# A change to a kernel

A Trainium2 kernel in raw Bass. Each change is traced through the code before it is run; then its result is given, and at the end why.

## The inputs

From the reference program:

~~~python
D_MODEL = 1024
BATCH = 1
SEQ = 256
DEPTH = 2
GRID_W = 64
N_HEADS = 16
N_KV_HEADS = 4
HEAD_DIM = D_MODEL // N_HEADS
GROUP = N_HEADS // N_KV_HEADS
Q_BLOCK = 128
ROPE_THETA = 10000.0
ATTN_QKV = N_HEADS * HEAD_DIM + 2 * N_KV_HEADS * HEAD_DIM
GLA_HEADS = 4
GLA_DK = D_MODEL // 2 // GLA_HEADS
GLA_DV = D_MODEL // GLA_HEADS
GLA_QK = GLA_HEADS * GLA_DK
GLA_V = GLA_HEADS * GLA_DV
GATE_RANK = 16
GATE_TAU = 16.0
GLA_CHUNK = 64
GLA_IN = 2 * GLA_QK + 2 * GLA_V + 2 * GATE_RANK
D_FF = 4 * D_MODEL
N_MIXERS = 2
N_ATTN = (DEPTH + 1) // 2
N_GLA = DEPTH // 2
EPS = 1e-6
N_ATTN_HEADS = 8
ATTN_HEAD_DIM = 64
ATTN_WIDTH = N_ATTN_HEADS * ATTN_HEAD_DIM
MOBA_BLOCK = 256
MOBA_TOPK = 3
Q_CHUNK = 16
CONV_WIDTH = 512
CONV_K = 3
N_BRANCH = 2
SPLIT_SIZES = (ATTN_WIDTH, ATTN_WIDTH, ATTN_WIDTH, CONV_WIDTH, CONV_WIDTH, CONV_WIDTH, D_MODEL, D_MODEL)
IN_COLS = sum(SPLIT_SIZES)
SPLIT_POINTS = tuple(int(s) for s in np.cumsum(SPLIT_SIZES)[:-1])
PEER_HEADS = 8
def setup_inputs(seed=0):
    out = dict(first_inputs(seed))
    for name, value in second_inputs(seed + 1).items():
        if name != "x":
            out[name + "_2"] = value
    return out
def setup_inputs(seed=0):
    import zlib
    import numpy as np
    out = dict(_drawn_inputs(seed))
    spreads = {}
    factors = {'attn_q_norm': 3.731, 'attn_k_norm': 3.43, 'norm2_g_2': 2.878, 'final_g_2': 2.91}
    for name, (base, spread) in spreads.items():
        noise = np.random.default_rng([zlib.crc32(name.encode()), seed]).standard_normal(out[name].shape)
        drawn = base * np.exp(spread * noise) if base else spread * noise
        out[name] = __import__('jax').numpy.asarray(drawn.astype(out[name].dtype))
    for name, factor in factors.items():
        out[name] = (out[name] * factor).astype(out[name].dtype)
    return out
~~~

## The kernel

This version passes the check below. Parts that the changes do not touch are left out, as marked.

~~~python
import math
from contextlib import ExitStack, contextmanager
import numpy as np
import concourse.bass as bass
from concourse import mybir
ALU = mybir.AluOpType
ACT = mybir.ActivationFunctionType
AX = mybir.AxisListType
F32 = mybir.dt.float32
F32R = mybir.dt.float32r
U32 = mybir.dt.uint32
P = 128
D = 1024
S = 256
T = S // P
KC = D // P
HALF = 512
EPS = 1e-6
SLOTS = 4
# ... lines 20 to 25 stand in the diff
N_CHUNKS = S // CHUNK
D_FF = 4 * D
LAYERS = 2
MH = 8
CONV_K = 3
ADA = 6 * D
PH, NKEYS, DKEY, TOPK = 8, 128, 128, 16
EXPERTS = NKEYS * NKEYS
STAGE_SEMS = 150
# ... lines 35 to 37 left out
SHIFT1, SCALE1, GATE1, SHIFT2, SCALE2, GATE2 = range(6)
class Chain:
    def __init__(self, eng, sem):
        self.eng, self.sem, self.n = eng, sem, 0
# ... lines 42 to 65 left out
class Stage:
    def __init__(self, nc, K, mem, name):
        K.stages += 1
        self.nc, self.K, self.mem, self.name, self.used = nc, K, mem, f"{name}{K.stages}", 0
    def sb(self, name, shape, dt=F32):
        return self.mem.enter_context(self.nc.sbuf_tensor(f"{self.name}_{name}", shape, dt))
    def ps(self, name, shape, dt=F32):
        return self.mem.enter_context(self.nc.psum_tensor(f"{self.name}_{name}", shape, dt))
# ... lines 74 to 80 left out
class Kept:
    pass
# ... lines 83 to 85 left out
        st = Stage(nc, K, mem, name)
# ... lines 87 to 90 left out
def ring_view(K, slot, k=KC):
    return K.ring[:, slot, :].rearrange("p (k n) -> p k n", k=k)
def begin_ring(nc, K):
    K.loaded = K.used = 0
    nc.all_engine_barrier(sems_to_clear=range(K.ring_in[0].num, K.ada_out.num + 1))
def start_panels(dma, K, panels, split_done=None, first=None):
    for src, k in panels:
        before = K.loaded - SLOTS
        if split_done is None:
            assert before < K.used
        elif before >= first:
            dma.wait_ge(split_done, 4 * (before - first) + 4)
        dma.dma_start(ring_view(K, K.loaded % SLOTS, k), src).then_inc(K.ring_in[K.loaded % SLOTS], 16)
        K.loaded += 1
def take_panels(K, n):
    first = K.used
    K.used += n
    return range(first, first + n)
def arrived(i):
    return 16 * (i // SLOTS + 1)
class Parts:
    def __init__(self, mem, nc, name, shape):
        self.hi, self.lo = (mem.enter_context(nc.sbuf_tensor(f"{name}_{n}", shape, F32R)) for n in ("hi", "lo"))
def rest_of(dve, out_lo, a, hi):
    return dve.tensor_tensor(out_lo, a, hi.bitcast(F32), ALU.subtract)
def three_passes(pe, out, lhs, rhs, at, to, start, stop, **more):
    pe.matmul(out, at(lhs.hi), to(rhs.hi), start=start, stop=False, **more)
    pe.matmul(out, at(lhs.hi), to(rhs.lo), start=False, stop=False, **more)
    return pe.matmul(out, at(lhs.lo), to(rhs.hi), start=False, stop=stop, **more)
# ... lines 120 to 122 left out
        loaded, made, gpsimd_own = map(st.sem, ("loaded", "made", "gpsimd_own"))
# ... lines 124 to 139 left out
def row_of(K, layer, n):
    return K.ada_dram[layer, n:n + 1, :].partition_broadcast(P)
def halves(a, n):
    t, h = n // 2, n % 2
    return a[:, 4 * h:4 * h + 4, t * P:(t + 1) * P]
def norm(nc, K, gain=None, hT=None, out=None, panels=(), there=None):
    with stage(nc, K, "norm") as st:
        xn = st.sb("xn", [P, T, D])
# ... lines 148 to 152 left out
        squared, ms_done, std_done, scaled, xn_done, turned, hi_done, loaded, stored, dve_own = map(
            st.sem, ("squared", "ms_done", "std_done", "scaled", "xn_done", "turned", "hi_done", "loaded",
                     "stored", "dve_own"))
# ... lines 156 to 212 left out
    hT, rows = memory.hT, memory.shared[:, 0, :]
    with stage(nc, K, "bridge") as st:
        xn = st.sb("xn", [P, T, D])
# ... lines 216 to 218 left out
        (squared, ms_done, std_done, x_done, scaled, xn_done, turned, hi_done, dve_own) = map(
            st.sem, ("squared", "ms_done", "std_done", "x_done", "scaled", "xn_done", "turned", "hi_done", "dve_own"))
# ... lines 221 to 289 left out
def mlp(nc, K, hT, w_in, w_out, conditions, following=(), rows=(), scale=None):
    PAIRS = D_FF // HALF
# ... lines 292 to 294 left out
    panels = take_panels(K, 2 * PAIRS)
# ... lines 296 to 298 left out
    K.loaded = panels[0] + 2 * PAIRS
# ... lines 300 to 479 left out
        self.K, self.sums, self.bank, self.xn, self.squares, self.rows, self.hT = K, sums, bank, xn, squares, rows, hT
# ... lines 481 to 574 left out
def gla(nc, K, A, memory, csum, gain, own_panels, out_panels, following):
    KINDS = ("k", "q", "v", "v", "gate", "gate")
    PANELS = len(KINDS)
    PIECES_IN = 4 * PANELS
    ALL = PIECES_IN + 8
    BUFFERS = 4
    hT, shared, keysT = memory.hT, memory.shared, memory.keysT
    panels = take_panels(K, PANELS + 2)
# ... lines 583 to 586 left out
        gate = st.sb("gate", [P, T, D])
# ... lines 588 to 594 left out
        sums = st.ps("sums", [P, 2, T, HALF])
# ... lines 596 to 608 left out
        def flat(a):
            return a[:].rearrange("p a n -> p (a n)")
# ... lines 611 to 625 left out
        def update(r, i):
            bank, column = place[r, i]
            return more[:, bank, column:column + S]
# ... lines 629 to 1040 left out
def attention(nc, K, A, memory, gain, own_panels, out_panels, following):
    PANELS, PIECES_IN, ALL, BUFFERS = 3, 12, 20, 4
    PAIRS = N_HEADS // 2
    GROUPS = ((0, 8), (1, N_KV), (0, 8))
    hT, shared, keysT = memory.hT, memory.shared, memory.keysT
    panels = take_panels(K, PANELS + 2)
# ... lines 1047 to 1060 left out
        top, shift, total, inverse = (st.sb(n, [P, 4 * PAIRS]) for n in ("top", "shift", "total", "inverse"))
        sums = st.ps("sums", [P, 2, T, HALF])
        more = st.ps("more", [P, 4, HALF])
        def flat(a):
            return a[:].rearrange("p a n -> p (a n)")
# ... lines 1066 to 1073 left out
        (scored, shift_done, exp_done, normed, turned, moved, pv_done, o_hi, o_moved, dve_own) = map(
            st.sem, ("scored", "shift_done", "exp_done", "normed", "turned", "moved", "pv_done", "o_hi", "o_moved",
                     "dve_own"))
# ... lines 1077 to 1398 left out
def block_one(nc, K, A, memory):
# ... lines 1400 to 1402 left out
    def wide(w, panels):
        return [(columns(w, n), KC) for n in panels]
    def pairs(layer, numbers):
        w_in, w_out = A.mlp_w_in[layer], A.mlp_w_out[layer]
# ... lines 1407 to 1412 left out
    hT = memory.hT
    begin_ring(nc, K)
    setup(nc, K, A, [])
    norm(nc, K, gain(0, 0), hT=hT, panels=wide(w_qkv, (0, 2)))
    attention(nc, K, A, memory, gain(1, 0), own_panels=wide(w_qkv, (1,)),
              out_panels=wide(w_o, range(2)), following=pairs(0, range(2)))
    mlp(nc, K, hT, A.mlp_w_in[0], A.mlp_w_out[0], conditions(0), following=wide(w_gla, (1, 0, 2, 3)),
        rows=[(memory.shared[:, 0, :], gain(0, 1).partition_broadcast(P))])
    norm(nc, K, hT=hT, there=memory.shared[:, 0, :])
    with nc.sbuf_tensor("csum0", [P, ADA], F32) as csum:
        gla(nc, K, A, memory, csum, gain(1, 1), own_panels=wide(w_gla, (4, 5)),
            out_panels=wide(A.gla_w_o[0], range(2)), following=pairs(1, range(2)))
    mlp(nc, K, hT, A.mlp_w_in[1], A.mlp_w_out[1], conditions(1), following=wide(A.w_in_2[0], range(SLOTS)),
        rows=[(memory.shared[:, 0, :], A.final_norm.rearrange("(a n) -> a n", a=1).partition_broadcast(P)),
              (memory.shared[:, 1, :], row_of(K, 0, SCALE1)),
              (K.mod[:, 0, :], A.norm1_g_2[0:1, :].partition_broadcast(P)),
              (K.mod[:, 1, :], row_of(K, 0, SHIFT1))],
        scale=memory.shared[:, 1, :])
    between_blocks(nc, K, A, memory)
class Tables:
    def __init__(self, st, K):
        self.K = K
# ... lines 1435 to 1437 left out
    def gpsimd(self, pool):
        own = Chain(pool, self.own_sem)
# ... lines 1440 to 1443 left out
        for own_keys in (far[:, 0:P], far[:, 2 * P:3 * P]):
            own(pool.affine_select(out=own_keys, in_=own_keys, compare_op=ALU.is_ge, fill=MASKED, base=0,
# ... lines 1446 to 1473 stand in the diff
        turn, o = rest[:, 0, 0:3 * P], rest[:, 1, 0:S]
        seen = (slice(0, P), slice(P, 3 * P))
        (hi_done, split_done, piece_used, bank_free, small_in,
         conv_done, conv_hi, conv_lo, pool_own) = map(
# ... lines 1478 to 1486 stand in the diff
        def head(a, h):
# ... lines 1488 to 1490 left out
        with nc.Block(no_gpsimd_drain=True) as block:
            @block.sync
# ... lines 1493 to 1501 stand in the diff
                start_panels(sp, K, own_panels, split_done, panels[0])
                start_panels(sp, K, following, split_done, panels[0])
# ... lines 1504 to 1519 left out
            def _(pe):
# ... lines 1521 to 1592 left out
                def merge(t, k, b):
                    if b == 0:
                        pe.wait_ge(split_done, 4 * PANELS + 4 + k + 1)
                    mm = three_passes(pe, sums[:, t, b, :], yc, w, lambda x: x[:, k, t * P:(t + 1) * P],
                                      lambda x: x[:, k % BUFFERS, b * HALF:(b + 1) * HALF],
                                      start=k == 0, stop=k == 3)
                    if k == 3:
                        mm.then_inc(merged, 1)
                def turn_back(t):
                    for b in range(2):
                        pe.wait_ge(gated, 2 * t + b + 1)
                        for k in range(4):
                            f = (4 * b + k) * P
                            mm = pe.transpose(sums[:, t, b, k * P:(k + 1) * P], gates[:, 0, t, f:f + P], K.ident[:])
                        mm.then_inc(back, 1)
# ... lines 1608 to 1618 stand in the diff
                    i, c = panels[p // 4], p % 4
                    if c == 0:
                        act.wait_ge(K.ring_in[i % SLOTS], arrived(i))
                    if p >= BUFFERS:
                        act.wait_ge(piece_used, p - BUFFERS + 1)
                    begin = 0
                    if p == 0:
                        begin = HALF
                        act.activation(w.hi[:, 0, 0:HALF], K.ring[:, i % SLOTS, 0:HALF], ACT.Copy).then_inc(half_hi, 1)
                    act.activation(w.hi[:, p % BUFFERS, begin:PIECE],
                                   K.ring[:, i % SLOTS, c * PIECE + begin:(c + 1) * PIECE],
                                   ACT.Copy).then_inc(hi_done, 1)
                def take_out(n):
# ... lines 1632 to 1637 stand in the diff
                        elif kind in turned:
                            ins = act.activation(turned[kind][:, 2 * b:2 * b + 2, :],
# ... lines 1640 to 1644 left out
                def exponentials(h):
# ... lines 1646 to 1648 left out
                    for t in range(T):
                        c = T * h + t
                        act.activation(probs[:, h % 2, seen[t]], score_of(h)[:, seen[t]], ACT.Exp, bias=shift[:, c:c + 1],
                                       scale=scale, accum_out=total[:, c:c + 1]).then_inc(exp_done, 1)
                def move(h):
                    act.wait_ge(turned_probs, h + 1)
# ... lines 1655 to 1660 stand in the diff
                for p in range(4 * PANELS + 8):
# ... lines 1662 to 1672 left out
                        hi_of(h // 2)
# ... lines 1674 to 1683 stand in the diff
                def lower(p):
                    i, c = panels[p // 4], p % 4
# ... lines 1686 to 1706 left out
                def normalise(h):
                    dve.wait_ge(exp_done, T * (h + 1))
                    c = slice(T * h, T * h + T)
                    own(dve.reciprocal(inverse[:, c], total[:, c]))
                    for t in range(T):
# ... lines 1712 to 1717 stand in the diff
                for p in range(4 * PANELS + 8):
# ... lines 1719 to 1725 left out
                        take(h // 2)
# ... lines 1727 to 1747 stand in the diff
    LAST = UNITS - 1
# ... lines 1749 to 1755 stand in the diff
    FEWER = PAIRS - 2
# ... lines 1757 to 1767 stand in the diff
        place = st.sb("place", [P, 2, 2, TOPK], U32)
        place_f = st.sb("place_f", [P, 2, 2, TOPK])
        sums, left = (st.sb(n, [P, 2, TOPK * TOPK]) for n in ("sums", "left"))
# ... lines 1771 to 1778 left out
        shift, total, inverse = (st.sb(n, [P, UNITS]) for n in ("shift", "total", "inverse"))
# ... lines 1780 to 1792 stand in the diff
            row_sources += [A.final_g_2.rearrange("(a n) -> a n", a=1)]
            row_targets += [K.mod[:, 0, :]]
# ... lines 1795 to 1799 left out
        row_parts = [slice(64 * (r // 2), 64 * (r // 2) + 1) for r in range(ROWS)]
        row_places = [keysT[row_parts[r], r % 2 * PH:(r % 2 + 1) * PH, :].rearrange("p h n -> p (h n)")
                      for r in range(ROWS)]
        SPREAD = {TOPK // GROUP * PH + 1 + 2 * r: r for r in range(ROWS)}
        first = st.ps("first", [P, 2, HALF])
        second = st.ps("second", [P, 2, HALF])
        third = st.ps("third", [P, 2, HALF])
        fourth = st.ps("fourth", [P, 2, HALF])
        made = (first, second)
        turn = (third, second)
# ... lines 1810 to 1814 left out
        def cut(t):
            return slice(t * P, (t + 1) * P)
        def scores_for(n):
# ... lines 1818 to 1828 stand in the diff
                     "gelu_done", "weight_done", "diagonal_ready", "v_used", "ones_there", "rows_there", "row_spread", "row_in",
                     "act_own", "dve_own"))
        (x_given, y_halves, last_squared, last_ms_done, last_std_done, last_there, last_turned, last_hi, last_lo,
         stored) = map(
            st.sem, ("x_given", "y_halves", "last_squared", "last_ms_done", "last_std_done", "last_there", "last_turned",
                     "last_hi", "last_lo", "stored"))
        back = (first, second)
        squares = third[:].rearrange("p b n -> p (b n)")
        def part(n):
            return slice(n * HALF, (n + 1) * HALF)
        def back_half(t, n):
            return back[t][:, n, :].rearrange("p (k n) -> p k n", k=4)
        def ring_pair(panel, n):
# ... lines 1842 to 1849 stand in the diff
            return i if i < FEWER else (i - FEWER) % PAIRS
# ... lines 1851 to 1862 left out
            return 16 * (turn_of(i) + 1)
# ... lines 1864 to 1880 stand in the diff
                if following:
# ... lines 1882 to 1893 left out
            def _(pool):
                def gather(i):
                    n, j = divmod(i, TOPK)
                    pool.indirect_dma_start(
                        pair(i), None, rows,
                        bass.IndirectOffsetOnAxis(ap=at[:, n, j:j + 1], axis=0)).then_inc(pair_in[slot_of(i)], 16)
# ... lines 1900 to 1909 stand in the diff
                pool.wait_ge(xn_done, 2 * T)
                gather(7)
                pool.wait_ge(h2_there, T)
                gather(8)
                pool.wait_ge(q_done, PH + 4)
                for i in range(9, ALL):
# ... lines 1916 to 1922 left out
                    elif i == BORROWED + 9:
                        pool.wait_ge(q_done, 2 * T * PH)
                    if i >= FEWER and i - FEWER not in (FEWER, FEWER + 1):
                        pool.wait_ge(v_used, before(i) + 1)
                    gather(i)
            @block.vector
# ... lines 1929 to 1935 stand in the diff
                def first_half(t):
                    dve.wait_ge(sq_done, 2 * t + 1)
                    dve.tensor_scalar(base[:, t:t + 1], ssq[:, 2 * t:2 * t + 1], 1.0 / D, EPS, ALU.mult,
                                      ALU.add).then_inc(base_done, 1)
                def normalise(t):
                    dve.wait_ge(std_done, t + 1)
                    own(dve.reciprocal(rstd[:, t:t + 1], std[:, t:t + 1]))
                    dve.wait_ge(x_done, 2 * t + 2)
                    for f in (0, HALF):
                        dve.scalar_tensor_tensor(
# ... lines 1946 to 1952 stand in the diff
                    dve.tensor_copy(halves(h2T, 2 * t + 1),
                                    turn[t][:, 1, :].rearrange("p (k n) -> p k n", k=4)).then_inc(dve_moved, 1)
                def experts_of(ks, width, wanted_by):
# ... lines 1956 to 1964 left out
                    places = K.places[:, 0:width].unsqueeze(1).unsqueeze(1)
# ... lines 1966 to 1972 left out
                    some = slice(max(ks.start, 1), ks.stop)
# ... lines 1974 to 1987 left out
                def choose_first_eight():
                    lo, small = slice(0, 8), left[:, 1, 0:64]
# ... lines 1990 to 2118 left out
                def weigh(g):
                    n, k = divmod(g, TOPK // GROUP)
                    some = slice(k * GROUP, (k + 1) * GROUP)
# ... lines 2122 to 2134 left out
                def give_last(n):
                    dve.wait_ge(y_halves, n + 1)
                    own(dve.tensor_tensor(added[:, part(n)], y[1][:, n, :], factor2[:, part(n)], ALU.mult))
# ... lines 2138 to 2149 stand in the diff
                normalise(0)
# ... lines 2151 to 2189 left out
            def _(act):
# ... lines 2191 to 2319 left out
                for h in range(2) if out is None else ():
# ... lines 2321 to 2337 stand in the diff
                        f = (4 * n + k) * P
                        mm = pe.transpose(turn[t][:, n, k * P:(k + 1) * P], xn[:, t, f:f + P], K.ident[:])
                    mm.then_inc(turned, 1)
                def project_step(s, some=range(KC)):
# ... lines 2342 to 2349 stand in the diff
                        if some.stop == KC:
                            pe.wait_ge(dve_moved, t + 1)
# ... lines 2352 to 2378 left out
                def turn_back(t, h, there):
                    pe.wait_ge(last_there, there)
                    for k in range(4):
                        f = (4 * h + k) * P
                        mm = pe.transpose(back[t][:, h, k * P:(k + 1) * P], last_x[:, f:f + P], K.ident[:])
                    mm.then_inc(last_turned, 1)
                def spread_row(r):
                    if r == 0:
                        pe.wait_ge(ones_there, 1)
                        pe.wait_ge(rows_there, 16 * ROWS)
                        pe.wait_ge(dots_done, TOPK * PH)
                    else:
                        pe.wait_ge(row_in, r)
                    for b in range(2):
# ... lines 2393 to 2401 stand in the diff
                project_step(1)
# ... lines 2403 to 2410 stand in the diff
                score(3)
# ... lines 2412 to 2437 left out
                for h in range(2) if out is None else ():
                    turn_back(1, h, 2 + h)
# ... lines 2440 to 2449 stand in the diff
    for l in range(LAYERS):
# ... lines 2451 to 2463 stand in the diff
    K.ada_dram = nc.dram_tensor("ada_rows", (LAYERS, 6, D), F32, kind="Internal").ap()
# ... lines 2465 to 2471 stand in the diff
        K.ada = sb("ada", [P, LAYERS, ADA // P])
        K.far = sb("far", [P, 3 * P])
        K.places = sb("places", [P, TOPK])
        K.ring_in = [kept.enter_context(nc.semaphore(f"ring_in{n}")) for n in range(SLOTS)]
        K.keys_in = kept.enter_context(nc.semaphore("keys_in"))
        K.mod_in = kept.enter_context(nc.semaphore("mod_in"))
        K.ada_out = kept.enter_context(nc.semaphore("ada_out"))
        K.rows_in = kept.enter_context(nc.semaphore("rows_in"))
        memory = Memory(nc, kept)
        block_one(nc, K, A, memory)
        block_two(nc, K, A, memory, out)
_INS = ["x", "norm_mix", "norm_mlp", "attn_w_qkv", "attn_q_norm", "attn_k_norm", "attn_w_o", "gla_w_in",
        "gla_w_gate_up", "gla_b_gate", "gla_out_norm", "gla_w_o", "mlp_w_in", "mlp_w_out", "final_norm",
        "c_2", "norm1_g_2", "norm2_g_2", "b_ada_2", "w_in_2", "w_attn_proj_2",
        "w_conv_proj_2", "w_out_2", "w_query_2", "final_g_2"]
# ... lines 2487 to 2494 left out
def kernel(**inputs):
# ... lines 2496 to 2500 left out
    A = Kept()
# ... lines 2502 to 2507 left out
    turned = _np.asarray(inputs["sub_keys_2"]).reshape(LAYERS, 2 * PH, NKEYS, P).transpose(0, 3, 1, 2)
    ins["keys_turned"] = declare("keys_turned", _np.ascontiguousarray(turned))
    turned = _np.asarray(inputs["conv_w_2"]).reshape(LAYERS, CONV_K, 4, P).transpose(0, 3, 1, 2)
    ins["conv_turned"] = declare("conv_turned", _np.ascontiguousarray(turned))
    turned = _np.asarray(inputs["w_ada_2"]).transpose(0, 2, 1).reshape(LAYERS, P, ADA // P, D)
# ... lines 2513 to 2519 left out
~~~

## The check

Each version is built for the chip and then run in the instruction-level simulator with its race detector on. The run must end, and the outputs must be finite and agree with the reference within bounds. A version can fail by a data race, a semaphore race, a deadlock, NaN or inf, wrong values, a read of memory that it has not written, or a refusal by the build. The simulator fills memory that was never written with NaN and refuses most reads of bytes that still belong to an earlier tile.

## Change 1, to the kernel above

~~~diff
--- before.py
+++ after.py
@@ -20,6 +20,7 @@
 PANEL = 4096
 PIECE = PANEL // 4
 PIECES = 3
+OUT_PIECES = 8
 N_HEADS, N_KV, HD = 16, 4, 64
 QK_HEADS = N_HEADS + N_KV
 GLA_H, GLA_DK, GLA_DV, CHUNK, RANK = 4, 128, 256, 64, 16
@@ -1446,28 +1447,34 @@
                                    pattern=[[-1, P]], channel_multiplier=1))
         own(pool.iota(self.few[:], pattern=[[1, TOPK]], base=0, channel_multiplier=0))
         own(pool.tensor_copy(self.K.places[:], self.few[:]))
-def mix(nc, K, A, l, hT, shared, keysT, first_panels, own_panels, following):
+def mix(nc, K, A, l, hT, memory, keysT, first_panels, own_panels, following):
     kinds = ["q", "k", "v", "b", "c", "h", 0, 1, 2, 3]
     PANELS = len(kinds)
     panels = take_panels(K, PANELS + 2)
+    out_panels = take_panels(K, 2)
     FIRST, EVERY = 9, 3
     BUFFERS = 4
     scale = HD ** -0.5
     sub_keys = A.keys_turned[l]
     with stage(nc, K, "mix") as st:
-        turned = {n: st.sb(n, [P, 4, S]) for n in ("q", "k", "b", "c", "h")}
-        v = st.sb("v", [P, T, HALF])
+        st.sb("factor_room", [P, D])
         gates = st.sb("gates", [P, 2, T, D])
         w = Parts(st.mem, nc, st.name, [P, BUFFERS, PIECE])
+        top, shift, total, inverse = (st.sb(n, [P, 2 * MH]) for n in ("top", "shift", "total", "inverse"))
+        conv_cols = st.sb("conv_cols", [P, CONV_K, 4])
+        ya, yc = Parts(st.mem, nc, f"{st.name}_ya", [P, 4, S]), Kept()
+        yc.hi, yc.lo = hT.hi[:, 0:4, :], hT.lo[:, 0:4, :]
+        y0 = Kept()
+        y0.hi, y0.lo = (a[:].rearrange("p k n -> p (k n)").rearrange("p (k n) -> p k n", k=KC) for a in (ya.hi, ya.lo))
+        yT = (y0, memory.yT)
+        assert nc.sbuf_base <= memory.top, (nc.sbuf_base, memory.top)
+        part = gates[:, 1, 1, :].rearrange("p (m n) -> p m n", m=4)
+        turned = {"c": st.sb("c", [P, 4, S])}
+        v = st.sb("v", [P, T, HALF])
         probs = st.sb("probs", [P, 2, 3 * P])
         probsT = st.sb("probsT", [P, 2, 3 * P])
-        top, shift, total, inverse = (st.sb(n, [P, 2 * MH]) for n in ("top", "shift", "total", "inverse"))
-        conv_cols = st.sb("conv_cols", [P, CONV_K, 4])
-        part = st.sb("part", [P, 4, S])
+        turned.update({n: st.sb(n, [P, 4, S]) for n in ("b", "h", "q", "k")})
         z = turned["h"]
-        yT = shared[:].rearrange("p r n -> p (r n)").rearrange("p (k n) -> p k n", k=KC)
-        ya, yc = Parts(st.mem, nc, f"{st.name}_ya", [P, 4, S]), Kept()
-        yc.hi, yc.lo = hT.hi[:, 0:4, :], hT.lo[:, 0:4, :]
         sums = st.ps("sums", [P, 2, 2, HALF])
         scores = st.ps("scores", [P, 2, HALF])
         rest = st.ps("rest", [P, 2, HALF])
@@ -1478,9 +1485,19 @@
             st.sem, ("hi_done", "split_done", "piece_used", "bank_free", "small_in",
                      "conv_done", "conv_hi", "conv_lo", "pool_own"))
         (scored, bias_done, shift_done, exp_done, normed, turned_probs, moved, pv_done, o_hi, o_moved, merged, gated,
-         back, dve_own, half_hi, half_lo) = map(
+         back, dve_own, half_hi, half_lo, gain_done, out_hi_done, out_split,
+         back_hi, back_lo) = map(
             st.sem, ("scored", "bias_done", "shift_done", "exp_done", "normed", "turned_probs", "moved", "pv_done",
-                     "o_hi", "o_moved", "merged", "gated", "back", "dve_own", "half_hi", "half_lo"))
+                     "o_hi", "o_moved", "merged", "gated", "back", "dve_own", "half_hi", "half_lo",
+                     "gain_done", "out_hi_done", "out_split", "back_hi", "back_lo"))
+        def out_raw(e):
+            return K.ring[:, out_panels[e // 4] % SLOTS, e % 4 * PIECE:(e % 4 + 1) * PIECE]
+        def out_lo(e):
+            return K.ring_lo[:, out_panels[e // 4] % SLOTS, e % 4 * PIECE:(e % 4 + 1) * PIECE]
+        def back_half(part, n):
+            return part[:, n % 2 * 4:n % 2 * 4 + 4, :]
+        def turned_back(n):
+            return sums[:, n // 2, n % 2, :].rearrange("p (k n) -> p k n", k=4)
         def head_at(slot, after):
             h, r = divmod(slot - FIRST - after, EVERY)
             return h if r == 0 and 0 <= h < MH else None
@@ -1493,9 +1510,11 @@
             def _(sp):
                 start_panels(sp, K, first_panels)
                 sp.dma_start(conv_cols[:], A.conv_turned[l]).then_inc(small_in, 16)
-                sp.dma_start(K.mod[:, 0, :], A.norm2_g_2[l:l + 1, :].partition_broadcast(P)).then_inc(K.mod_in, 16)
+                sp.dma_start(gates[:, 0, 0, :], A.norm2_g_2[l:l + 1, :].partition_broadcast(P)).then_inc(K.mod_in, 16)
                 sp.wait_ge(K.ada_out, 16 * (l + 1))
+                sp.dma_start(K.mod[:, 0, :], row_of(K, l, SCALE2)).then_inc(K.mod_in, 16)
                 sp.dma_start(K.mod[:, 1, :], row_of(K, l, SHIFT2)).then_inc(K.mod_in, 16)
+                sp.dma_start(memory.factor1[:], row_of(K, l, GATE1)).then_inc(K.mod_in, 16)
                 for n in range(2):
                     some = slice(n * PH, (n + 1) * PH)
                     sp.dma_start(keysT[:, some, :], sub_keys[:, some, :]).then_inc(K.keys_in, 16)
@@ -1608,11 +1627,17 @@
                 for k in range(4):
                     for b in range(2):
                         merge(0, k, b)
-                for b in range(2):
-                    for k in range(4):
-                        merge(1, k, b)
+                for k in range(4):
+                    merge(1, k, 0)
                 turn_back(0)
-                turn_back(1)
+                for k in range(4):
+                    merge(1, k, 1)
+                pe.wait_ge(back_lo, 2)
+                for n in range(2):
+                    pe.wait_ge(out_split, 4 * n + 4)
+                    residual_half(pe, K, sums[:, 0, n, :], yT[0], memory.out_hi, out_panels[n] % SLOTS, n)
+                    if n == 0:
+                        turn_back(1)
             @block.scalar
             def _(act):
                 def split(p):
@@ -1632,6 +1657,8 @@
                     kind = kinds[n]
                     act.wait_ge(piece_used, 4 * n + 4)
                     for b in range(2):
+                        if kind == 2 and b == 1:
+                            act.wait_ge(conv_done, 1)
                         a = sums[:, n % 2, b, :]
                         if kind == "v":
                             ins = act.activation(v[:, b, :], a, ACT.Copy)
@@ -1655,6 +1682,19 @@
                     if h >= 2:
                         act.wait_ge(pv_done, h - 1)
                     act.activation(probsT[:, h % 2, :], turn, ACT.Copy).then_inc(moved, 1)
+                def out_high(e):
+                    if e % 4 == 0:
+                        i = out_panels[e // 4]
+                        act.wait_ge(K.ring_in[i % SLOTS], arrived(i))
+                    if e == 0:
+                        act.wait_ge(scored, MH)
+                    elif e == 2:
+                        act.wait_ge(conv_done, 1)
+                    elif e == 4:
+                        act.wait_ge(pv_done, MH)
+                    elif e == 7:
+                        act.wait_ge(conv_lo, 1)
+                    act.activation(memory.out_hi[e][:], out_raw(e), ACT.Copy).then_inc(out_hi_done, 1)
                 def hi_of(pair):
                     act.wait_ge(pv_done, 2 * pair + 2)
                     act.activation(ya.hi[:, pair, :], o, ACT.Copy).then_inc(o_hi, 1)
@@ -1674,10 +1714,11 @@
                     if p == 4 * PANELS + 3:
                         act.wait_ge(conv_done, 1)
                         act.activation(yc.hi, turned["c"][:], ACT.Copy).then_inc(conv_hi, 1)
-                for n in (0, 1, 2):
+                    if p >= 4 * PANELS:
+                        out_high(p - 4 * PANELS)
+                for n in range(4):
                     act.wait_ge(back, n + 1)
-                    act.activation(halves(yT, n), sums[:, n // 2, n % 2, :].rearrange("p (k n) -> p k n", k=4),
-                                   ACT.Copy)
+                    act.activation(back_half(yT[n // 2].hi, n), turned_back(n), ACT.Copy).then_inc(back_hi, 1)
             @block.vector
             def _(dve):
                 own = Chain(dve, dve_own)
@@ -1712,6 +1753,13 @@
                         a, by = probs[:, h % 2, seen[t]], inverse[:, T * h + t:T * h + t + 1]
                         ins = dve.tensor_scalar(a, a, by, None, ALU.mult)
                     ins.then_inc(normed, 1)
+                def out_low(e):
+                    dve.wait_ge(out_hi_done, e + 1)
+                    rest_of(dve, out_lo(e), out_raw(e), memory.out_hi[e][:]).then_inc(out_split, 1)
+                def back_low(n):
+                    dve.wait_ge(back_hi, n + 1)
+                    rest_of(dve, back_half(yT[n // 2].lo, n), turned_back(n),
+                            back_half(yT[n // 2].hi, n)).then_inc(back_lo, 1)
                 def take(pair):
                     dve.wait_ge(o_hi, pair + 1)
                     rest_of(dve, ya.lo[:, pair, :], o, ya.hi[:, pair, :]).then_inc(o_moved, 1)
@@ -1727,21 +1775,42 @@
                     if p == 4 * PANELS + 3:
                         dve.wait_ge(conv_hi, 1)
                         rest_of(dve, yc.lo, turned["c"][:], yc.hi).then_inc(conv_lo, 1)
+                    if 4 * PANELS <= p < 4 * PANELS + OUT_PIECES - 1:
+                        out_low(p - 4 * PANELS)
+                    if p == 2 * BUFFERS:
+                        dve.wait_ge(K.mod_in, 64 * (l + 1))
+                        dve.scalar_tensor_tensor(out=K.mod[:, 0, :], in0=K.mod[:, 0, :], scalar=1.0,
+                                                 in1=gates[:, 0, 0, :], op0=ALU.add, op1=ALU.mult).then_inc(gain_done, 1)
                 dve.wait_ge(bank_free, 2 * PANELS)
                 dve.wait_ge(piece_used, 4 * PANELS + 4)
                 for t, to in enumerate((scores, rest)):
                     own(dve.tensor_tensor(gates[:, 0, t, :], gates[:, 0, t, :],
                                           to[:].rearrange("p b n -> p (b n)"), ALU.mult))
-                for t in range(T):
-                    for b in range(2):
-                        f = slice(b * HALF, (b + 1) * HALF)
-                        dve.wait_ge(merged, 2 * t + b + 1)
-                        own(dve.tensor_tensor(gates[:, 1, t, f], gates[:, 1, t, f], sums[:, t, b, :], ALU.mult))
-                        dve.tensor_tensor(gates[:, 0, t, f], gates[:, 0, t, f], gates[:, 1, t, f],
-                                          ALU.add).then_inc(gated, 1)
-                dve.wait_ge(back, 2 * T)
-                dve.tensor_copy(halves(yT, 2 * T - 1), sums[:, 1, 1, :].rearrange("p (k n) -> p k n", k=4))
-def experts(nc, K, A, l, hT, scores, shared, keysT, following=(), out=None):
+                def gate(t, b):
+                    f = slice(b * HALF, (b + 1) * HALF)
+                    dve.wait_ge(merged, 2 * t + b + 1)
+                    own(dve.tensor_tensor(gates[:, 1, t, f], gates[:, 1, t, f], sums[:, t, b, :], ALU.mult))
+                    dve.tensor_tensor(gates[:, 0, t, f], gates[:, 0, t, f], gates[:, 1, t, f],
+                                      ALU.add).then_inc(gated, 1)
+                for b in range(2):
+                    gate(0, b)
+                out_low(OUT_PIECES - 1)
+                gate(1, 0)
+                for n in range(2):
+                    back_low(n)
+                gate(1, 1)
+                for n in range(2, 4):
+                    back_low(n)
+def residual_half(pe, K, to, yT, out_hi, slot, n):
+    for k in range(KC):
+        f = k % 2 * HALF
+        hi = out_hi[4 * n + k // 2][:, f:f + HALF]
+        lo = K.ring_lo[:, slot, k * HALF:(k + 1) * HALF]
+        pe.matmul(to, yT.hi[:, k, :], hi, start=k == 0, stop=False)
+        pe.matmul(to, yT.hi[:, k, :], lo, start=False, stop=False)
+        mm = pe.matmul(to, yT.lo[:, k, :], hi, start=False, stop=k == KC - 1)
+    return mm
+def experts(nc, K, A, l, hT, scores, shared, keysT, memory, following=(), out=None):
     PAIRS = 13
     GROUP = 4
     UNITS = T * PH
@@ -1749,7 +1818,8 @@
     ALL = UNITS * TOPK
     rows = A.experts_uv.rearrange("l e a d -> (l e) (a d)")
     SINGLES = range(ALL - 3 * GROUP, ALL)
-    out_panels, panels = take_panels(K, 2), take_panels(K, SLOTS)
+    panels = take_panels(K, SLOTS)
+    out_slots = [(panels[0] - 2 + n) % SLOTS for n in range(2)]
     queries = [(A.w_query_2[l][:, n * HALF:(n + 1) * HALF].rearrange("(k p) n -> p k n", p=P), KC) for n in (2, 3)]
     steps = [(c, t) for first in (0, PH) for t in range(T) for c in range(first, first + PH)]
     EARLY = PH + 4
@@ -1757,11 +1827,11 @@
     BORROWED = FEWER + 8 * PAIRS
     LATE = [range(n, n + TOPK // GROUP) for n in range(EARLY, 2 * T * PH, TOPK // GROUP)]
     with stage(nc, K, "experts") as st:
-        yT = shared[:].rearrange("p r n -> p (r n)").rearrange("p (k n) -> p k n", k=KC)
-        u_first = st.sb("u_first", [P, 2, D])
+        st.sb("factor_pair_room", [P, 2 * D])
+        factor1 = memory.factor1
         xn = st.sb("xn", [P, T, D])
         h2T = st.sb("h2T", [P, KC, S])
-        v_slot = st.sb("v_slot", [P, 8, D])
+        v_slot = st.sb("v_slot", [P, 2, D])
         q = st.sb("q", [P, 2, S])
         rest = st.sb("rest", [P, 2, 2 * NKEYS])
         value = st.sb("value", [P, 2, 2, TOPK])
@@ -1780,13 +1850,12 @@
         ssq, base, std, rstd = (st.sb(n, [P, 2 * T]) for n in ("ssq", "base", "std", "rstd"))
         last_ssq, last_ms, last_std, last_rstd = (st.sb(f"last_{n}", [P, 2 * T]) for n in ("ssq", "ms", "std", "rstd"))
         diagonal = st.sb("diagonal", [P, TOPK, P])
-        extra = st.sb("extra", [P, 2, D])
-        factor1, scale2 = v_slot[:, 6, :], v_slot[:, 7, :]
         factor2, scaled = xn[:, 0, :], xn[:, 1, :]
         last_x = xn[:, 1, :]
         added, gained = (h2T[:, 4 * n:4 * n + 4, :].rearrange("p k n -> p (k n)") for n in range(2))
         scale1 = scores[:, 0, 0:4, :].rearrange("p h n -> p (h n)")
         ones = st.sb("ones", [P, P])
+        assert nc.sbuf_base <= memory.top, (nc.sbuf_base, memory.top)
         row_sources = [K.ada_dram[l, GATE2:GATE2 + 1, :]]
         row_targets = [factor2]
         if out is not None:
@@ -1818,11 +1887,10 @@
             return {0: 2, 1: 4, 2: 8, 4: T * PH + 4, 6: T * PH + PH, 8: T * PH + PH}.get(n, len(steps))
         y = (first, fourth)
         pair_in = [st.pool_sem(f"pair_in{n}") for n in range(PAIRS)]
-        (factor_in, mod_in, res_done, x_done, sq_done, base_done, std_done, scaled_x, xn_done, turned, act_moved,
-         dve_moved, h2_there, first_one, first_eight, res_part, part_in) = map(
-            st.sem, ("factor_in", "mod_in", "res_done", "x_done", "sq_done", "base_done", "std_done", "scaled_x",
-                     "xn_done", "turned", "act_moved", "dve_moved", "h2_there", "first_one", "first_eight", "res_part",
-                     "part_in"))
+        (res_done, x_done, sq_done, base_done, std_done, scaled_x, xn_done, turned, act_moved,
+         dve_moved, h2_there, first_one, first_eight) = map(
+            st.sem, ("res_done", "x_done", "sq_done", "base_done", "std_done", "scaled_x",
+                     "xn_done", "turned", "act_moved", "dve_moved", "h2_there", "first_one", "first_eight"))
         (q_done, q_moved, scored, scores_moved, at_ready, shift_done, e_done, dots_done, gelu_done, weight_done,
          diagonal_ready, v_used, ones_there, rows_there, row_spread, row_in, act_own, dve_own) = map(
             st.sem, ("q_done", "q_moved", "scored", "scores_moved", "at_ready", "shift_done", "e_done", "dots_done",
@@ -1842,8 +1910,7 @@
             return K.ring[:, panel % SLOTS, n * 2 * D:(n + 1) * 2 * D]
         def flat(a):
             return a.rearrange("p a d -> p (a d)")
-        early = [flat(u_first[:]), flat(v_slot[:, 0:2, :]), flat(v_slot[:, 2:4, :]), flat(v_slot[:, 4:6, :]),
-                 flat(extra[:]), flat(shared[:]), flat(v_slot[:, 6:8, :]), flat(K.mod[:]), flat(xn[:]),
+        early = [flat(v_slot[:]), *(a[:] for a in memory.low_pairs), flat(shared[:]), memory.factor_pair[:], flat(K.mod[:]), flat(xn[:]),
                  *(ring_pair(panels[n // 2], n % 2) for n in range(4))]
         late = early[0:7] + [ring_pair(panels[2 + n // 2], n % 2) for n in range(4)] + early[11:]
         def slot_of(i):
@@ -1864,17 +1931,9 @@
         with nc.Block() as block:
             @block.sync
             def _(sp):
-                sp.wait_ge(K.ada_out, 16 * (l + 1))
-                sp.dma_start(factor1, row_of(K, l, GATE1)).then_inc(factor_in, 16)
-                sp.dma_start(scale2, row_of(K, l, SCALE2)).then_inc(mod_in, 16)
-                sp.wait_ge(res_part, 1)
-                there, (source, _) = ring_view(K, panels[2] % SLOTS), queries[0]
-                sp.dma_start(there[:, 0:6, :], source[:, 0:6, :]).then_inc(part_in, 16)
-                sp.wait_ge(res_done, 3)
-                sp.dma_start(there[:, 6:KC, :], source[:, 6:KC, :]).then_inc(K.ring_in[panels[2] % SLOTS], 16)
-                K.loaded += 1
-                sp.wait_ge(res_done, 4)
-                start_panels(sp, K, queries[1:2])
+                for n, source in enumerate(queries):
+                    sp.wait_ge(res_done, n + 1)
+                    start_panels(sp, K, [source])
                 sp.wait_ge(scored, len(steps))
                 for source, there in zip(row_sources, row_places):
                     sp.dma_start(there, source).then_inc(rows_there, 16)
@@ -1900,10 +1959,12 @@
                 pool.wait_ge(first_one, 1)
                 gather(0)
                 pool.wait_ge(first_eight, 1)
-                for i in range(1, 5):
+                pool.wait_ge(res_done, 1)
+                gather(1)
+                gather(2)
+                pool.wait_ge(res_done, 2)
+                for i in range(3, 6):
                     gather(i)
-                pool.wait_ge(res_done, 2 * T)
-                gather(5)
                 pool.wait_ge(x_done, 2 * T)
                 gather(6)
                 pool.wait_ge(at_ready, 1)
@@ -1929,7 +1990,8 @@
             def _(dve):
                 own = Chain(dve, dve_own)
                 def add(t, n):
-                    dve.wait_ge(res_done, 2 * t + n + 1)
+                    if t:
+                        dve.wait_ge(res_done, n + 1)
                     f = slice(n * HALF, (n + 1) * HALF)
                     own(dve.tensor_tensor(xn[:, t, f], made[t][:, n, :], factor1[:, f], ALU.mult))
                     dve.tensor_tensor(K.x[:, t, f], K.x[:, t, f], xn[:, t, f], ALU.add).then_inc(x_done, 1)
@@ -1946,7 +2008,7 @@
                             out=xn[:, t, f:f + HALF], in0=K.x[:, t, f:f + HALF], scalar=rstd[:, t:t + 1],
                             in1=K.mod[:, 0, f:f + HALF], op0=ALU.mult, op1=ALU.mult).then_inc(scaled_x, 1)
                     for f in (0, HALF):
-                        dve.wait_ge(scaled_x, 1 + 2 * t + f // HALF + 1)
+                        dve.wait_ge(scaled_x, 2 * t + f // HALF + 1)
                         dve.tensor_tensor(xn[:, t, f:f + HALF], xn[:, t, f:f + HALF], K.mod[:, 1, f:f + HALF],
                                           ALU.add).then_inc(xn_done, 1)
                     dve.wait_ge(turned, 2 * t + 2)
@@ -2138,12 +2200,6 @@
                     dve.tensor_tensor(K.x[:, 1, part(n)], K.x[:, 1, part(n)], added[:, part(n)],
                                       ALU.add).then_inc(x_given, 1)
                 dve.memset(ones[:], 1.0).then_inc(ones_there, 1)
-                dve.wait_ge(K.mod_in, 32 * (l + 1))
-                dve.wait_ge(mod_in, 16)
-                dve.scalar_tensor_tensor(out=K.mod[:, 0, :], in0=scale2, scalar=1.0, in1=K.mod[:, 0, :],
-                                         op0=ALU.add, op1=ALU.mult).then_inc(scaled_x, 1)
-                dve.wait_ge(scaled_x, 1)
-                dve.wait_ge(factor_in, 16)
                 add(0, 0)
                 first_half(0)
                 add(0, 1)
@@ -2321,17 +2377,8 @@
                     take_back(1, h)
             @block.tensor
             def _(pe):
-                def residual(t, n, some):
-                    if t == 0 and some.start == 0:
-                        i = out_panels[n]
-                        pe.wait_ge(K.ring_in[i % SLOTS], arrived(i))
-                    for k in some:
-                        mm = pe.matmul(made[t][:, n, :], yT[:, k, t * P:(t + 1) * P],
-                                       ring_view(K, out_panels[n] % SLOTS)[:, k, :], start=k == 0, stop=k == KC - 1)
-                    if (t, n, some.stop) == (1, 0, 6):
-                        mm.then_inc(res_part, 1)
-                    if some.stop == KC:
-                        mm.then_inc(res_done, 1)
+                def residual(n):
+                    residual_half(pe, K, made[1][:, n, :], memory.yT, memory.out_hi, out_slots[n], n).then_inc(res_done, 1)
                 def transposes(t, n):
                     pe.wait_ge(xn_done, 2 * t + n + 1)
                     for k in range(4):
@@ -2342,8 +2389,6 @@
                     c, t = steps[s]
                     if c % 4 == 0 and some.start == 0:
                         pe.wait_ge(K.ring_in[panels[c // 4] % SLOTS], arrived(panels[c // 4]))
-                    if c == PH and some.start == 0:
-                        pe.wait_ge(part_in, 16)
                     if c == 0:
                         if some.start == 0:
                             pe.wait_ge(act_moved, t + 1)
@@ -2393,9 +2438,7 @@
                         mm = pe.matmul(third[:, b, :], ones[row_parts[r], :], row_places[r][:, b * HALF:(b + 1) * HALF],
                                        start=True, stop=True)
                     mm.then_inc(row_spread, 1)
-                residual(0, 0, range(0, KC))
-                residual(0, 1, range(0, KC))
-                residual(1, 0, range(0, 6))
+                residual(0)
                 transposes(0, 0)
                 transposes(0, 1)
                 project_step(0)
@@ -2403,8 +2446,7 @@
                 pe.wait_ge(K.keys_in, 32 * l + 32)
                 score(0)
                 score(1)
-                residual(1, 0, range(6, KC))
-                residual(1, 1, range(0, KC))
+                residual(1)
                 project_step(2)
                 project_step(3)
                 score(2)
@@ -2440,10 +2482,23 @@
 class Memory:
     def __init__(self, nc, kept):
         self.keysT = kept.enter_context(nc.sbuf_tensor("keysT", [P, 2 * PH, P], F32))
+        where = nc.sbuf_base
         self.shared = kept.enter_context(nc.sbuf_tensor("shared", [P, 2, D], F32))
+        self.yT = Kept()
+        self.yT.hi, self.yT.lo = (nc.alloc_sbuf_tensor_at(f"yT_{n}", [P, KC, P], F32R, offset=where + i * D * 4)
+                                  for i, n in enumerate(("hi", "lo")))
         where = nc.sbuf_base
         self.hT = Parts(kept, nc, "mix_hT", [P, KC, S])
         self.scores = nc.alloc_sbuf_tensor_at("scores", [P, T, PH, 2 * NKEYS], F32, offset=where)
+        where = nc.sbuf_base
+        self.factor1 = nc.alloc_sbuf_tensor_at("factor1", [P, D], F32, offset=where)
+        self.factor_pair = nc.alloc_sbuf_tensor_at("factor_pair", [P, 2 * D], F32, offset=where)
+        self.beside = where + D * 4
+        self.top = nc.sbuf_top - OUT_PIECES * PIECE * 4
+        places = [self.top + n * PIECE * 4 for n in reversed(range(OUT_PIECES))]
+        self.out_hi = [nc.alloc_sbuf_tensor_at(f"out_hi{n}", [P, PIECE], F32R, offset=a) for n, a in enumerate(places)]
+        self.low_pairs = [nc.alloc_sbuf_tensor_at(f"low_pair{n}", [P, 2 * D], F32, offset=a)
+                          for n, a in enumerate(places[1::2])]
 def block_two(nc, K, A, memory, out):
     def wide(w, panels):
         return [(columns(w, n), KC) for n in panels]
@@ -2451,13 +2506,13 @@
         w_in, w_out, w_query = (w[l] for w in (A.w_in_2, A.w_out_2, A.w_query_2))
         proj = [w[l].rearrange("(k p) n -> p k n", p=P) for w in (A.w_attn_proj_2, A.w_conv_proj_2)]
         keysT, hT, scores, shared = memory.keysT, memory.hT, memory.scores, memory.shared
-        mix(nc, K, A, l, hT, shared, keysT, first_panels=wide(w_in, range(2, SLOTS)) if l else (),
+        mix(nc, K, A, l, hT, memory, keysT, first_panels=wide(w_in, range(2, SLOTS)) if l else (),
             own_panels=wide(w_in, range(SLOTS, 10)),
             following=[(w, 4) for w in proj] + wide(w_out, range(2)) + wide(w_query, range(2)))
         if l + 1 < LAYERS:
-            experts(nc, K, A, l, hT, scores, shared, keysT, following=wide(A.w_in_2[l + 1], range(2)))
+            experts(nc, K, A, l, hT, scores, shared, keysT, memory, following=wide(A.w_in_2[l + 1], range(2)))
         else:
-            experts(nc, K, A, l, hT, scores, shared, keysT, out=out)
+            experts(nc, K, A, l, hT, scores, shared, keysT, memory, out=out)
 def program(nc, A, out):
     K = Kept()
     K.stages = K.pool_sems = 0
@@ -2465,7 +2520,9 @@
     with ExitStack() as kept:
         def sb(name, shape, dt=F32):
             return kept.enter_context(nc.sbuf_tensor(name, shape, dt))
+        ring_at = -(-nc.sbuf_base // 32) * 32
         K.ring = sb("ring", [P, SLOTS, PANEL])
+        K.ring_lo = nc.alloc_sbuf_tensor_at("ring_lo", [P, SLOTS, PANEL], F32R, offset=ring_at)
         K.x = sb("x", [P, T, D])
         K.mod = sb("mod", [P, 2, D])
         K.ident = sb("ident", [P, P])
~~~

### Trace

1. Diff, in order.
 - `OUT_PIECES = 8`.
 - mix takes two more panels (12 and 13 relative). SBUF order becomes `factor_room`, `gates`, `w`, smalls, `ya`, an assert, then `c, v, probs, probsT, b, h, q, k`. `part` becomes a view of `gates[:, 1, 1, :]`.
 - Five semaphores and view helpers are new. SP issues four `mod_in` DMAs.
 - PE tail is reordered and token tile 0's output projection runs in mix. ACT gains `out_high` and four `back_hi` copies, DVE gains `out_low`, `back_low` and the gain.
 - experts loses `u_first`, `extra` and six rows of `v_slot`. Its `early` list, SP, pool, DVE and PE orders change.
 - `Memory` gains `yT`, `factor1`, `factor_pair`, `out_hi` and `low_pairs`. `K.ring_lo` aliases the ring.

2. Space, in bytes. Kept: ring 65536, x 8192, mod 8192, ident 512, ada 384, far 1536, places 64, keysT 8192, shared 8192, hT 16384 = 117184. Mix up to its assert: 4096 + 16384 + 32768 + 256 + 64 (conv_cols padded) + 8192 = 61760, giving 178944. With the 208 KiB the Trainium skill's SBUF page calls usable, `top` is 212992 - 32768 = 180224: 1280 spare, less any small constants below. The rest adds 4096 + 4096 + 6144 + 16384 = 30720, ending at 209664, the old mix total. Experts drops 12 rows and adds 4, so 8 * 4096 = 32768 less, exactly what `top` withholds. The asserts hold if the old stages fitted and `sbuf_top` is about that value.

3. `out_hi` over live mix tensors? Offsets from `top` with the base at its highest: c 0-4K, v 4-8K, probs 8-11K, probsT 11-14K, b 14-18K, h 18-22K, q 22-26K, k 26-30K. Pieces 0 and 1 cover 24-32K: q and k, guarded by `scored, MH`. Pieces 2 and 3 cover 16-24K: b, h, q, guarded by `conv_done`. Pieces 4 to 6 cover 4-16K: v, probs, probsT, b, guarded by `pv_done, MH`. Piece 7 covers c, guarded by `conv_lo`. ACT keeps the waits cumulative, and a lower base only moves tensors toward later, safer guards. Closed.

4. Ring. Panel 12 loads after `split_done` 36, panel 13 after 40, queries 14 and 15 after 44 and 48. The last two use the slots of 10 and 11, so 12 and 13 stay. `out_slots` is `(panels[0] - 2 + n) % SLOTS`, and experts starts at 14, so it names 12 and 13. Queries 16 and 17 overwrite them after `res_done` 1 and 2. The `assert before < K.used` sees 12 < 18. Each ring semaphore still gets one 16 per panel, so removing `part_in` leaves `arrived(panels[2])` right.

5. Splitting. `out_low(e)` waits `out_hi_done, e + 1`, and ACT already waited for arrival. It writes `ring_lo` at the same addresses it reads, element for element. For k = 5, n = 1 the hi operand is `out_hi[6]` columns 512-1023. That piece holds row blocks 4 and 5 of panel 13, matching `k * HALF`. Both matmul operands are F32R.

6. Does the loop deadlock? At p = 40 ACT waits for all scores; head 7's score slot is head 6's, 9 + 18 = 27. At p = 44 it waits `pv_done` 8. The exact offset of the last PV lies in omitted lines. At p = 47 it waits `conv_lo`, made by DVE at p = 43. DVE at 43 needs `conv_hi`, made by ACT at 43 before `out_high(3)`. No printed cycle.

7. The `mod_in` wait. Four DMAs per layer give 64 and 128, matching `64 * (l + 1)`. SP issues them before `own_panels`, and DVE at p = 8 is still inside the first panels. All four must be complete, so the shared semaphore is not read at an ambiguous count.

8. `gain_done` has no printed waiter. Can ACT overwrite `gates[:, 0, 0, :]` before DVE reads it? Kind 0 is panel 6. ACT waits `piece_used` 28, PE consumes splits up to 28, and DVE issues those after p = 8. The skill calls the VectorE queue strict FIFO with a drain after each op, so a later DVE completion covers this read. Closed. The gates-backed `part` is guarded at `kind == 2 and b == 1` by `conv_done`; b is the token tile, as in `v[:, b, :]`.

9. Tail on PE: merges (0,0), (0,1), (1,0), `turn_back(0)`, merge (1,1), wait `back_lo` 2, residual half 0, `turn_back(1)`, residual half 1. `merged` rises 1 to 4 in the order of `gate`. DVE runs gate(0,0), gate(0,1), `out_low(7)`, gate(1,0), `back_low` 0 and 1, gate(1,1), `back_low` 2 and 3. gate(1,1) needs `merged` 4, issued before PE's wait. `back_low(0)` needs `back_hi` 1, from `back` 1, from `gated` 1. `out_split` 8 needs piece 7, already done. No cycle.

10. Banks. Residual halves write banks 0 and 1 only after `back_lo` 2, so ACT's and DVE's reads of them have ended. `turn_back(1)` writes bank 2 after `gated` 3 and bank 3 after 4. ACT and DVE read one half in sequence through `back_hi`. y0 overwrites `ya` after its projection matmuls, earlier on PE. No collision.

11. Experts reads `made[0]`, that is `first`, with no PE write before it in experts. Who wrote it? Mix's residual wrote `sums[:, 0, n, :]`, banks 0 and 1. Both are the first PSUM tensors of their stages and two banks in that part, so the bytes coincide. Nothing clears PSUM data between stages by any printed line, and the stage boundary orders the read. The bytes were written, although under a different raw tensor name; no Tile release is involved here. This is the riskiest point.

12. Gathers. Pair 0 is `v_slot`. Pairs 1 and 2 are `low_pairs[0]`, `[1]`, over `out_hi` 0-3, after `res_done` 1. Pairs 3, 4 and 5 cover `out_hi` 4-7 and `shared` (yT), after `res_done` 2. Pair 6 covers `factor1`, after `x_done` 4. The list has 1 + 4 + 1 + 1 + 1 + 1 + 4 = 13 entries, equal to `PAIRS`; `late` is 7 + 4 + 2 = 13.

13. Counts: `scaled_x` loses the gain's increment and its waits lose the 1. `add(1, n)` waits `res_done, n + 1`. `factor1` landed before the stage change because DVE waited 64 in mix.

14. Weighing: no certain fault. Residual risks are the cross-stage PSUM read of step 11, the narrow space margin and the omitted head offsets. The riskiest access, `made[0]`, is closed by `residual_half(pe, K, sums[:, 0, n, :], ...)` writing the same banks before the stage ends. The forecast is a pass.

Verdict before the run: it passes the check (chance of passing: 77 in 100).

### Result

The version read memory that it had not written, or went out of bounds.

~~~text
RuntimeError: Attempt to read data for psum tensor experts10_first (id: 15) accessed memory that's potentially conflicting with
  - mix9_sums (line 74, 
~~~

## Trying a fix

Step 11 of the trace names this access and dismisses the name change: `made[0]` is `experts10_first` (id 15), while the bytes were written as `mix9_sums`, whose allocation line 74 is named before the message is cut. The repair must carry token tile 0 across stages under one kept name.

~~~diff
--- before.py
+++ after.py
@@ -1636,5 +1636,6 @@
                 for n in range(2):
                     pe.wait_ge(out_split, 4 * n + 4)
-                    residual_half(pe, K, sums[:, 0, n, :], yT[0], memory.out_hi, out_panels[n] % SLOTS, n)
+                    residual_half(pe, K, sums[:, 0, n, :], yT[0], memory.out_hi, out_panels[n] % SLOTS,
+                                  n).then_inc(merged, 1)
                     if n == 0:
                         turn_back(1)
@@ -1802,4 +1803,9 @@
                 for n in range(2, 4):
                     back_low(n)
+                carried = memory.scores[:, 0, 0:4, :].rearrange("p h n -> p (h n)")
+                for n in range(2):
+                    f = slice(n * HALF, (n + 1) * HALF)
+                    dve.wait_ge(merged, 2 * T + n + 1)
+                    dve.tensor_tensor(carried[:, f], sums[:, 0, n, :], memory.factor1[:, f], ALU.mult)
 def residual_half(pe, K, to, yT, out_hi, slot, n):
     for k in range(KC):
@@ -1991,9 +1997,11 @@
                 own = Chain(dve, dve_own)
                 def add(t, n):
+                    f = slice(n * HALF, (n + 1) * HALF)
+                    term = scale1[:, f]
                     if t:
                         dve.wait_ge(res_done, n + 1)
-                    f = slice(n * HALF, (n + 1) * HALF)
-                    own(dve.tensor_tensor(xn[:, t, f], made[t][:, n, :], factor1[:, f], ALU.mult))
-                    dve.tensor_tensor(K.x[:, t, f], K.x[:, t, f], xn[:, t, f], ALU.add).then_inc(x_done, 1)
+                        own(dve.tensor_tensor(xn[:, t, f], made[t][:, n, :], factor1[:, f], ALU.mult))
+                        term = xn[:, t, f]
+                    dve.tensor_tensor(K.x[:, t, f], K.x[:, t, f], term, ALU.add).then_inc(x_done, 1)
                 def first_half(t):
                     dve.wait_ge(sq_done, 2 * t + 1)
~~~

VectorE now reads `sums` inside mix, at `merged` 5 and 6, and leaves the gated product in the kept `scores`, which experts reads under that same name. The `hT` bytes below it are dead once the merges end, `x_done` keeps its counts, and no space or semaphore is added. The risks are a left-out late use of `hT`, an early write of `scores`, and a later fault that this one hid. Chance of passing: 76 in 100.

The patched version passed the check.

The run confirms that, with the product of token tile 0 formed in `mix` and left in `memory.scores`, the check passes; the patched version was not run on a chip. The patch removes the refused read: `add(0, n)` no longer reads `first`. Two multiplications move to the tail of `mix`. That `hT` and `scores` are free there rests partly on left-out lines. No other place to mend shows.

## Why change 1 failed

The rule that decides is the stated check: most reads of bytes that still belong to an earlier tile are refused, this one among them. Ownership follows the tensor through which the bytes were written, not the bank address. `mix` and `experts` each make their own PSUM tensors with `st.ps`.

Before the change, `residual(0, 0, ...)` and `residual(0, 1, ...)` filled `made[0]` in `experts` itself, so the read in `add(0, n)` met bytes of its own tensor.

On a chip the PSUM page says data persists across executes, and only TensorE, VectorE and ScalarE writes change it. If `first` sits on the banks of `sums[:, 0]`, as the message indicates, the value would likely survive; not run. This looks like a checker-only objection.

The trace in hindsight. Step 11 went wrong. It closed on "The bytes were written" and "no Tile release is involved here", although the check as printed refuses most reads of bytes that still belong to an earlier tile, and `Stage.ps` enters each tensor through `self.mem.enter_context(self.nc.psum_tensor(...))`, so the tensor that reads changes with the stage and the owner of the bytes does not. Those lines sufficed. Step 14 repeated the error by citing the write under the old name as the closing line.

Step 2 also miscounts the rows of `experts`. Its "8 * 4096 = 32768 less" is right, but "12 rows" and "adds 4" are not: `u_first` 2, `extra` 2 and `v_slot` 6 make 10 rows removed, and the room adds 2. The conclusion of step 8 stands on VectorE order plus the `split_done` wait chain; the drain that it mentions is not a data-visibility fence.

To carry over. When a change moves a producer into an earlier stage but leaves its consumer in a later one, check that both use one tensor whose allocation spans the two stages; the same bank address does not satisfy a checker that tracks ownership.
